# A change to a kernel

A Trainium2 kernel in raw Bass. Each change is traced through the code before it is run; then its result is given, and at the end why.

## The inputs

From the reference program:

~~~python
D_MODEL = 1024
BATCH = 1
SEQ = 512
DEPTH = 2
N_A_LAYERS = DEPTH // 2
N_B_LAYERS = DEPTH - N_A_LAYERS
D_FF = 4 * D_MODEL
NORM_EPS = 1e-6
NEG = -1e30
DIFF_HEAD_DIM = 64
DIFF_HEADS = D_MODEL // (2 * DIFF_HEAD_DIM)
Q_BLOCK = 128
REL_BUCKETS = 32
REL_MAX_DIST = 128
REL_HEADS = 2 * DIFF_HEADS
NSA_HEAD_DIM = 64
NSA_HEADS = D_MODEL // NSA_HEAD_DIM
NSA_KV_HEADS = 4
NSA_GROUP = NSA_HEADS // NSA_KV_HEADS
CMP_LEN = 32
CMP_STRIDE = 16
CMP_HIDDEN = 256
SLC_LEN = 64
SLC_TOPK = 16
SLC_FORCED_LOCAL = 2
FORCE_BONUS = 1e4
WINDOW = 512
NSA_Q_BLOCK = 32
NSA_IN_COLS = NSA_HEADS * NSA_HEAD_DIM + 3 * NSA_HEADS
KV_COLS = 6 * NSA_KV_HEADS * NSA_HEAD_DIM
DEPTH_2 = 1
D_MIX = D_MODEL
SSD_WIDTH = D_MIX // 2
SSD_HEAD_DIM = 64
SSD_HEADS = SSD_WIDTH // SSD_HEAD_DIM
SSD_GROUPS = 2
SSD_STATE = 128
SSD_CONV = 4
SSD_CHUNK = 128
ATTN_WIDTH = D_MIX // 4
ATTN_HEAD_DIM = 64
ATTN_HEADS = ATTN_WIDTH // ATTN_HEAD_DIM
ATTN_BLOCK = 128
CONV_KERNEL = 31
N_EXPERT_GROUPS = 4
def setup_inputs(seed=0):
    out = dict(first_inputs(seed))
    for name, value in second_inputs(seed + 1).items():
        if name != "x":
            out[name + "_2"] = value
    return out
def setup_inputs(seed=0):
    import zlib
    import numpy as np
    out = dict(_drawn_inputs(seed))
    spreads = {}
    factors = {'attn_norm': 4.241,
     'a_subln': 5.806,
     'kv_ada_b': 6.801,
     'kv_norm': 8.0,
     'cmp_pos': 4.323,
     'norm_mix_g_2': 5.763,
     'ssd_conv_b_2': 6.833,
     'ssd_d_2': 64.0,
     'ssd_norm_g_2': 8.0,
     'fox_f_bias_2': 48.872,
     'fox_norm_g_2': 8.0,
     'cm_conv_b_2': 8.0,
     'cm_ln_g_2': 8.0,
     'cm_ln_b_2': 8.0,
     'norm_ffn_g_2': 5.463,
     'b_router_group_2': 8.0,
     'b_router_expert_2': 8.0,
     'final_norm_g_2': 8.287}
    for name, (base, spread) in spreads.items():
        noise = np.random.default_rng([zlib.crc32(name.encode()), seed]).standard_normal(out[name].shape)
        drawn = base * np.exp(spread * noise) if base else spread * noise
        out[name] = __import__('jax').numpy.asarray(drawn.astype(out[name].dtype))
    for name, factor in factors.items():
        out[name] = (out[name] * factor).astype(out[name].dtype)
    return out
~~~

## The kernel

This version passes the check below. Parts that the changes do not touch are left out, as marked.

~~~python
import math
from contextlib import ExitStack
import numpy as np
import concourse.bass as bass
from concourse import mybir
F32 = mybir.dt.float32
I32 = mybir.dt.int32
U32 = mybir.dt.uint32
ACT = mybir.ActivationFunctionType
ALU = mybir.AluOpType
AX = mybir.AxisListType
P = 128
T = 512
NT = T // P
D = 1024
KT = D // P
CH = 4096
RING = 4
EPS = 1e-6
# ... lines 20 to 39 left out
STREAM = {}
def stream_plan():
    at = 0
# ... lines 43 to 49 left out
VEC = {}
def vec_plan():
    at = 0
# ... lines 53 to 67 left out
    at = 0
# ... lines 69 to 77 left out
    def __init__(self, eng, sem, base=0):
        self.eng, self.sem, self.base, self.n = eng, sem, base, 0
    def link(self, ins):
        self.n += 1
        ins.then_inc(self.sem, 1)
        self.eng.wait_ge(self.sem, self.base + self.n)
# ... lines 84 to 92 left out
    def sem(self, name):
        s = self.stack.enter_context(self.nc.semaphore(name))
        self.sems.append(s)
        return s
# ... lines 97 to 102 left out
    at, n = VEC[name]
    return m.vec[0:rows, at:at + n]
def con(m, name, rows=P):
    at, n = CON[name]
# ... lines 107 to 109 left out
def load_stream(m, sp, n0, n1):
    first, count = STREAM["nsa"]
# ... lines 112 to 132 left out
    at, n = STREAM[name]
# ... lines 134 to 142 left out
        last = pe.matmul(out[:, j:j + 1], acc[:, j * P:(j + 1) * P], m.ones[:, 0:1],
                         start=True, stop=True)
    return last
def phase_start(nc, m):
    at, n = STREAM["ada_a"]
    with Phase(nc) as ph:
        sem = ph.sem
        small, consts, xin, sig, chn, acc_ready, row_sum, mod_done, bias_mm, bias_sb, lamc, sqd, summed, rooted, inverse = (
# ... lines 151 to 154 left out
        acc = m.big[:, 0:1024].rearrange("p (b n) -> p b n", b=2)
        lamt = m.big[:, 11000:11000 + 256]
        with nc.Block(no_gpsimd_drain=True) as block:
# ... lines 158 to 185 left out
            def _(dve):
# ... lines 187 to 205 left out
                for i in range(n):
                    chunk, full, v = ring_chunk(m, at + i)
                    dve.wait_ge(full, v)
                    if i >= 2:
                        dve.wait_ge(row_sum, i - 1)
                    accumulate_ada(m, dve, c1, chunk, m.cact, acc[:, i % 2, :], 512).then_inc(acc_ready, 1)
                    dve.wait_ge(acc_ready, i + 1)
                    dve.sem_inc(m.free[(at + i) % RING], 1)
# ... lines 214 to 220 left out
                    if i == n - 1:
                        dve.wait_ge(rooted, 1)
# ... lines 223 to 229 left out
            def _(pe):
# ... lines 231 to 235 left out
                for i in range(n):
                    if i == 2:
                        for k in range(KT):
                            pe.wait_ge(sqd, k + 1)
                            for j in range(NT):
                                last = pe.matmul(m.ps[:, 3 + j, 0:1], m.hT[:, k, j * P:(j + 1) * P], m.ones[:, 0:1],
                                                 start=(k == 0), stop=(k == KT - 1))
                        last.then_inc(summed, 1)
# ... lines 244 to 246 left out
                    sum_rows(m, pe, acc[:, i % 2, :], m.ps[:, 1 + i % 2, 0:4], 4).then_inc(row_sum, 1)
                pe.wait_ge(inverse, 1)
                spread_rows(m, pe, m.ps[:, 7, :], m.st[:, 0:NT])
def inverse_rms_rows(m, pe_done, n, dve, c1, st, sums, width, asked, rooted):
    dve.wait_ge(pe_done, n)
    if len(sums.shape) > len(st.shape):
        c1.link(dve.tensor_reduce(st, sums, AX.X, ALU.add))
        sums = st
    dve.tensor_scalar(st, sums, 1.0 / width, EPS, ALU.mult, ALU.add).then_inc(asked, 1)
    dve.wait_ge(rooted, 1)
# ... lines 257 to 260 left out
def square_sums(m, pe, sq, out):
    for i in range(NT):
        last = pe.matmul(out[:, i:i + 1], sq[:, i * P:(i + 1) * P], m.ones[:, 0:1], start=True, stop=True)
    return last
class Squares:
    def __init__(self, m, first):
        self.acc = m.hT[:, first + 2, :]
        self.last = m.hT[:, first + 1, :]
        self.at = lambda j: self.acc if j == 0 else m.hT[:, first + j % 2, :]
def square_rows(m, act, sq, scale, j, freed, sqd, tile=None):
    f = j if tile is None else tile
    if j >= 3:
        act.wait_ge(freed, j - 2)
    if scale is None:
        act.activation(sq.at(j), m.xT[:, f, :], ACT.Square).then_inc(sqd, 1)
    else:
        act.activation(sq.at(j), m.xT[:, f, :], ACT.Square, scale=scale[:, f:f + 1]).then_inc(sqd, 1)
def add_squares(dve, sq, j, sqd, freed):
    dve.wait_ge(sqd, j + 1)
    if j >= 2:
        dve.wait_ge(freed, j - 1)
    dve.tensor_tensor(sq.acc, sq.acc, sq.at(j), ALU.add).then_inc(freed, 1)
def sum_squares(m, pe, out, parts):
    for i in range(NT):
        for j, (sq, factor) in enumerate(parts):
            ins = pe.matmul(out[:, i:i + 1], sq[:, i * P:(i + 1) * P], factor[:, 0:1], start=(j == 0),
                            stop=(j == len(parts) - 1))
    return ins
def spread_rows(m, pe, out, st):
    for i in range(NT):
        ins = pe.matmul(out[:, i * P:(i + 1) * P], st[:, i:i + 1].to_broadcast([P, P]), con(m, "ident"),
                        start=True, stop=True)
    return ins
def keep_busy(m, pe, bank, n):
    for _ in range(n):
        pe.matmul(m.ps[:, bank, 0:P], con(m, "ident"), con(m, "ident"), start=True, stop=True)
def scale_rows(m, dve, outs, scaled):
    for j, (_, out) in enumerate(outs):
        for k in range(KT):
            dve.scalar_tensor_tensor(out[:, k, :], m.xT[:, k, :], m.gain[:, 8 * j + k:8 * j + k + 1], m.ps[:, 7, :],
                                     ALU.mult, ALU.mult).then_inc(scaled, 1)
def shift_rows(act, outs, scaled, h_ok):
    for j, (shift, out) in enumerate(outs):
        for k in range(KT):
            act.wait_ge(scaled, KT * j + k + 1)
            act.activation(out[:, k, :], out[:, k, :], ACT.Identity, bias=shift[:, k:k + 1]).then_inc(h_ok, 1)
# ... lines 307 to 310 left out
def phase_diff(nc, m):
    at, _ = STREAM["diff"]
# ... lines 313 to 322 left out
    sq = take(9472, 1024).rearrange("p (s t) -> p s t", s=2)
    acc = take(13568, 1024).rearrange("p (s n) -> p s n", s=2)
    st = take(14592, 64)
# ... lines 326 to 335 left out
    with Phase(nc) as ph:
        sem = ph.sem
# ... lines 338 to 343 left out
        with nc.Block(no_gpsimd_drain=True) as block:
# ... lines 345 to 515 left out
            def _(dve):
# ... lines 517 to 521 left out
                def bias(h, i):
# ... lines 523 to 584 left out
def phase_residual(nc, m, name, actT, gate, gains, parts=(), silu=()):
    at, n = STREAM[name]
    sq = Squares(m, 0)
    with Phase(nc) as ph:
        sem = ph.sem
        mm, added, sqd, freed, summed, whole, rooted, inverse = (sem(x) for x in (
# ... lines 591 to 596 left out
        with nc.Block(no_gpsimd_drain=True) as block:
# ... lines 598 to 604 left out
            def _(pe):
                for c in range(2):
                    chunk, full, v = ring_chunk(m, at + c)
# ... lines 608 to 672 left out
def phase_mlp(nc, m, name1, name2, shift, gate, cvec, mod_out, mod_bias, width, gains, inner=None):
# ... lines 674 to 677 left out
    H = T // 2
    PRODUCTS = 7
    at, n = STREAM[name1]
    fills = name1 == "mlp1_b"
    def modulation(dve, n, j0, j1, o, done, total):
        slot = n % RING
# ... lines 684 to 692 left out
    t1, t2, t4 = (quad(oflat, 4 * H * j) for j in range(3))
    s1, s2 = (oflat[:, 3072 + 512 * j:3584 + 512 * j].rearrange("p (k f) -> p k f", k=4) for j in range(2))
    s4 = m.rs[:].rearrange("p (k f) -> p k f", k=4)
    p1, u2, u3, u4 = (m.tmp[:, 1024 + H * j:1024 + H * (j + 1)] for j in range(4))
    bank = dict(P1=0, P6=1, P5=2, P7=3, P2=4, P4=5, P3=6)
    b11, b12, b21, b22 = m.hT[:, 0:4, 0:H], m.hT[:, 0:4, H:T], m.hT[:, 4:8, 0:H], m.hT[:, 4:8, H:T]
    pairs = [(c, q) for c in range(1, 8) for q in range(2)]
    def chunk1(c):
        return (at + 2 * c) % RING, 16 * ((at + 2 * c) // RING + 1)
# ... lines 702 to 705 left out
    with Phase(nc) as ph:
        sem = ph.sem
        mm, relu, cond_in, cond_ok, mod_done, chn, zeroed, hs, h_ok = (sem(s) for s in (
            "mm", "relu", "cond_in", "cond_ok", "mod_done", "chn", "zeroed", "hs", "h_ok"))
        prod, t_ok, t3_ok, s12_ok, s3_ok, s4_ok, p1_ok, u2_ok, u3_ok, u4_ok, c11, c12, c21, c22, flat = (sem(s) for s in (
# ... lines 711 to 713 left out
        with nc.Block(no_gpsimd_drain=True) as block:
# ... lines 715 to 727 left out
            def _(pe):
                def product(name, a, b):
                    out = m.ps[:, bank[name], 0:H]
                    for k in range(4):
                        ins = pe.matmul(out, a[:, k, :], b[:, k, :], start=(k == 0), stop=(k == 3))
                    ins.then_inc(prod, 1)
# ... lines 734 to 737 left out
                chunk, full, v = ring_chunk(m, at)
                pe.wait_ge(full, v)
                w = chunk.rearrange("p (k n) -> p k n", k=8)
# ... lines 741 to 748 left out
                pe.sem_inc(m.free[at % RING], 1)
                pe.wait_ge(t_ok, 1)
                pe.wait_ge(relu, 4)
                pe.wait_ge(cond_ok, 1)
                for i, (c, q) in enumerate(pairs):
                    if q == 0:
                        pe.wait_ge(m.full[chunk1(c)[0]], chunk1(c)[1])
                    a11, a12, a21, a22 = quarters(c, q)
# ... lines 757 to 762 stand in the diff
                    product("P6", s2, t2)
                    if i:
                        pe.wait_ge(u4_ok, i)
                        pe.wait_ge(c22, i)
                    product("P5", s1, t1)
                    if i:
                        pe.wait_ge(u3_ok, i)
                    pe.wait_ge(s3_ok, i + 1)
                    pe.wait_ge(t3_ok, 1)
                    product("P7", a21, b12)
                    if i:
                        pe.wait_ge(c11, i)
                    product("P2", a12, b21)
                    if i:
                        pe.wait_ge(c21, i)
                    product("P4", a22, t4)
                    if i:
# ... lines 780 to 788 stand in the diff
                    part = hid[:, f, h * H:(h + 1) * H]
                    act.activation(part, part, ACT.Relu).then_inc(flat, 1)
                    act.wait_ge(flat, n)
                    act.activation(part, part, ACT.Square)
                shift_rows(act, outs, hs, h_ok)
                act.wait_ge(cond_in, 1)
# ... lines 795 to 800 left out
                for i, (c, q) in enumerate(pairs):
                    f, g = 4 * c + q, 4 * c + 2 + q
                    act.wait_ge(prod, PRODUCTS * i + 1)
                    if i:
                        act.wait_ge(c11, i)
                    act.activation(p1, m.ps[:, bank["P1"], 0:H], ACT.Copy).then_inc(p1_ok, 1)
# ... lines 807 to 815 left out
            def _(dve):
                c1 = Chain(dve, chn)
                def sums_a(c, q):
                    a11, a12, a21, a22 = quarters(c, q)
                    if q == 0:
                        dve.wait_ge(m.full[chunk1(c)[0]], chunk1(c)[1])
                    c1.link(dve.tensor_tensor(s1, a21, a22, ALU.add))
                    dve.tensor_tensor(s2, s1, a11, ALU.subtract).then_inc(s12_ok, 1)
                    dve.tensor_tensor(a21, a11, a21, ALU.subtract).then_inc(s3_ok, 1)
                def sums_b(c, q, i):
                    dve.wait_ge(s12_ok, i + 1)
                    dve.tensor_tensor(s4, quarters(c, q)[1], s2, ALU.subtract).then_inc(s4_ok, 1)
# ... lines 828 to 833 left out
                dve.tensor_tensor(t4, b21, t2, ALU.subtract).then_inc(t_ok, 1)
                sums_a(*pairs[0])
                sums_b(*pairs[0], 0)
# ... lines 837 to 840 left out
                dve.tensor_tensor(b12, b22, b12, ALU.subtract).then_inc(t3_ok, 1)
                for i, (c, q) in enumerate(pairs):
                    f, g = 4 * c + q, 4 * c + 2 + q
                    ps = lambda name: m.ps[:, bank[name], 0:H]
                    done = PRODUCTS * i
                    dve.wait_ge(p1_ok, i + 1)
                    dve.wait_ge(prod, done + 2)
                    dve.tensor_tensor(u2, p1, ps("P6"), ALU.add).then_inc(u2_ok, 1)
                    dve.wait_ge(u2_ok, i + 1)
                    dve.wait_ge(prod, done + 3)
                    dve.tensor_tensor(u4, u2, ps("P5"), ALU.add).then_inc(u4_ok, 1)
                    dve.wait_ge(prod, done + 4)
                    dve.tensor_tensor(u3, u2, ps("P7"), ALU.add).then_inc(u3_ok, 1)
                    dve.wait_ge(u3_ok, i + 1)
                    dve.tensor_tensor(hid[:, g, H:T], u3, ps("P5"), ALU.add).then_inc(c22, 1)
                    if i + 1 < len(pairs):
                        sums_a(*pairs[i + 1])
                    dve.wait_ge(prod, done + 5)
                    dve.tensor_tensor(hid[:, f, 0:H], p1, ps("P2"), ALU.add).then_inc(c11, 1)
                    ada(c, 2 * q, 2 * q + 1)
                    dve.wait_ge(prod, done + 6)
                    dve.tensor_tensor(hid[:, g, 0:H], u3, ps("P4"), ALU.add).then_inc(c21, 1)
                    dve.wait_ge(prod, done + 7)
                    dve.wait_ge(u4_ok, i + 1)
                    dve.tensor_tensor(hid[:, f, H:T], u4, ps("P3"), ALU.add).then_inc(c12, 1)
                    if i + 1 < len(pairs):
                        sums_b(*pairs[i + 1], i + 1)
                    ada(c, 2 * q + 1, 2 * q + 2)
                dve.wait_ge(mod_done, 8 * tiles)
                dve.tensor_tensor(mod_out[:, 0:8 * tiles], mod_out[:, 0:8 * tiles], mod_bias[:, 0:8 * tiles], ALU.add)
    at2, n2 = STREAM[name2]
    sq1, sq2 = Squares(m, 0), Squares(m, 3)
    steps = [(half, c, k) for half in range(2) for c in range(4) for k in range(4)]
    order = [4 * half + j for half in range(2) for j in (2, 3, 0, 1)]
# ... lines 875 to 880 stand in the diff
        w = m.ring[:, chunk2(half, c)[0], :].rearrange("p (k n) -> p k n", k=8)
        return w[:, k, 0:256], w[:, 4 + k, 0:256], w[:, k, 256:512], w[:, 4 + k, 256:512]
    def row_quarters(c, k):
        return hid[:, 8 * c + k, 0:H], hid[:, 8 * c + k, H:T], hid[:, 8 * c + 4 + k, 0:H], hid[:, 8 * c + 4 + k, H:T]
    def sums_of(s):
        return [oflat[:, 1536 * (s % 2) + 256 * j:1536 * (s % 2) + 256 * (j + 1)] for j in range(6)]
    with Phase(nc) as ph:
        sem = ph.sem
# ... lines 889 to 894 stand in the diff
        with nc.Block(no_gpsimd_drain=True) as block:
            @block.sync
            def _(sp):
# ... lines 898 to 982 stand in the diff
                c1 = Chain(dve, chn)
                def sums(s):
                    half, c, k = steps[s]
                    a11, a12, a21, a22 = weight_quarters(half, c, k)
                    b11, b12, b21, b22 = row_quarters(c, k)
                    s1, s2, s4, t1, t2, t4 = sums_of(s)
# ... lines 989 to 995 stand in the diff
                    if half == 0:
                        c1.link(dve.tensor_tensor(t1, b12, b11, ALU.subtract))
                        dve.tensor_tensor(t2, b22, t1, ALU.subtract).then_inc(st12_ok, 1)
                        dve.tensor_tensor(a21, a11, a21, ALU.subtract).then_inc(chn, 1)
                        c1.n += 1
                        dve.tensor_tensor(b12, b22, b12, ALU.subtract).then_inc(st3_ok, 1)
                    else:
                        c1.link(dve.tensor_tensor(t2, b11, b12, ALU.add))
                        dve.tensor_tensor(t1, b22, t2, ALU.subtract).then_inc(st12_ok, 1)
                        dve.tensor_tensor(a21, a11, a21, ALU.subtract).then_inc(st3_ok, 1)
                    dve.wait_ge(st12_ok, s + 1)
                    c1.link(dve.tensor_tensor(s4, a12, s2, ALU.subtract))
                    dve.tensor_tensor(t4, b21, t2, ALU.subtract).then_inc(st4_ok, 1)
                def joined(f, h):
                    for q in range(2):
                        x = m.xT[:, f + q, h * H:(h + 1) * H]
                        ins = dve.scalar_tensor_tensor(x, cres[:, q * H:(q + 1) * H], gate[:, f + q:f + q + 1], x, ALU.mult, ALU.add)
                        c1.n += 1
                        ins.then_inc(chn, 1)
                        if f % 4 == 2 and h == 0 or f % 4 == 0 and h == 1:
                            dve.wait_ge(chn, c1.n)
                            dve.sem_inc(added, 1)
# ... lines 1018 to 1055 stand in the diff
                        sums(s + 1)
                    i = 4 * half + c
# ... lines 1058 to 1067 stand in the diff
                    g = m.gain[:, 8 * j:8 * j + 8]
                    ins = dve.scalar_tensor_tensor(g, scale, 1.0, gain, ALU.add, ALU.mult)
# ... lines 1070 to 1081 stand in the diff
                    dve.wait_ge(rooted, 2)
                    dve.reciprocal(m.st[:, NT:2 * NT], m.st[:, NT:2 * NT])
def phase_cmp(nc, m):
    at, _ = STREAM["cmp"]
    b = m.big
    hkv = m.hkv
# ... lines 1088 to 1091 left out
    with Phase(nc) as ph:
        sem = ph.sem
        kv, split, posd, fc, zeroed, act1, kc, vc, gl, done, hs, h_ok = (sem(s) for s in (
            "kv", "split", "posd", "fc", "zeroed", "act1", "kc", "vc", "gl", "done", "hs", "h_ok"))
# ... lines 1096 to 1103 left out
        with nc.Block(no_gpsimd_drain=True) as block:
# ... lines 1105 to 1113 left out
            def _(pe):
                chunk, full, v = ring_chunk(m, at)
                pe.wait_ge(full, v)
                keep_busy(m, pe, 5, 7)
                w = chunk.rearrange("p (k n) -> p k n", k=8)
# ... lines 1119 to 1132 left out
                pe.sem_inc(m.free[at % RING], 1)
                pe.wait_ge(split, 16)
                for s in range(2):
                    chunk, full, v = ring_chunk(m, at + 1 + s)
                    pe.wait_ge(full, v)
# ... lines 1138 to 1145 left out
                    pe.sem_inc(m.free[(at + 1 + s) % RING], 1)
# ... lines 1147 to 1193 left out
def phase_nsa(nc, m):
    at, _ = STREAM["nsa"]
# ... lines 1196 to 1204 left out
    slot = lambda j: m.ring[:, (at + j) % RING, 1024:1024 + 2560].rearrange("p (h n) -> p h n", h=2)
# ... lines 1206 to 1222 left out
    bank = lambda i, h: 2 * (i % 2) + h
# ... lines 1224 to 1226 left out
    with Phase(nc) as ph:
        sem = ph.sem
# ... lines 1229 to 1235 left out
        with nc.Block(no_gpsimd_drain=True) as block:
# ... lines 1237 to 1438 left out
            def _(dve):
# ... lines 1440 to 1445 left out
                def bias(n, which):
# ... lines 1447 to 1459 left out
                def scale(n):
# ... lines 1461 to 1514 left out
    at = 0
# ... lines 1516 to 1523 left out
    at, n = MIX[name]
    return m.big[:, at:at + n]
def phase_mix(nc, m):
    at, _ = STREAM["mix"]
# ... lines 1528 to 1574 left out
    steps = [(g, c) for g in range(2) for c in range(NT)]
    early = lambda n: sum(1 for g, c in steps[:n + 1] if c < NT - 1)
    late = lambda n: sum(1 for g, c in steps[:n + 1] if c)
    with Phase(nc) as ph:
        sem = ph.sem
# ... lines 1580 to 1583 left out
        xt, rb, er_ok, msk, dexp, xd, bt, btc, cbt, cpr, mready, yd, st, stn, fin = (sem(s) for s in (
            "xt", "rb", "er_ok", "msk", "dexp", "xd", "bt", "btc", "cbt", "cpr", "mready", "yd", "st", "stn", "fin"))
        nbs, nbc, score, biased, fexp, inv, scaled, tr, tr_a, tr_d, pv, o_sb = (sem(s) for s in (
            "nbs", "nbc", "score", "biased", "fexp", "inv", "scaled", "tr", "tr_a", "tr_d", "pv", "o_sb"))
        tz, zd, zo, mean_in, cent, sqd, paired, stat, rooted = (sem(s) for s in (
# ... lines 1589 to 1593 left out
        with nc.Block(no_gpsimd_drain=True) as block:
# ... lines 1595 to 1602 left out
            def _(pe):
                def piece(n, k0, k1):
                    c, j = n // 4 + 1, n % 4
                    chunk, full, val = ring_chunk(m, at + c)
# ... lines 1607 to 1649 left out
                def products(n):
                    g, c = steps[n]
                    cols = slice(c * P, (c + 1) * P)
                    pe.matmul(m.ps[:, 6, 0:P], xbc[:, 4 + g, cols], xbc[:, 6 + g, cols], start=True, stop=True).then_inc(cbt, 1)
                def outputs(n):
                    g, c = steps[n]
                    pe.wait_ge(mready, n + 1)
                    if n == 0:
                        pe.wait_ge(ev_a, 10)
                    if n == NT:
                        pe.wait_ge(fin, 2)
                    if c:
                        pe.wait_ge(cpr, late(n))
                        pe.wait_ge(stn, early(n - 1))
                    for r2 in range(2):
                        for part in range(2 if c else 1):
                            for r in (2 * r2, 2 * r2 + 1):
                                o = 64 * (r % 2)
                                lhs = prev[:, g, r * HD:(r + 1) * HD] if part else xdt[:, n % 2, r * HD:(r + 1) * HD]
                                rhs = hn(er[:, n % 2, :])[:, r, :] if part else hn(dm[:, n % 2, :])[:, r, :]
                                last = pe.matmul(m.ps[o:o + 64, 2 + r2, c * P:(c + 1) * P], lhs, rhs,
                                                 start=(part == 0), stop=(part == 1 or c == 0))
                    last.then_inc(yd, 1)
# ... lines 1673 to 1726 left out
                chunk, full, val = ring_chunk(m, at)
# ... lines 1728 to 1916 left out
            def _(dve):
# ... lines 1918 to 1975 left out
                def bias(n, which):
# ... lines 1977 to 1984 left out
                def scale(n):
# ... lines 1986 to 2134 left out
def phase_route(nc, m):
    rows = m.big[:, 8192:12288].rearrange("p (i n) -> p i n", i=NT)
    s = m.tmp
    at = [0]
# ... lines 2139 to 2146 left out
    both = take(NT * EXPERTS).rearrange("p (i n) -> p i n", i=NT)
# ... lines 2148 to 2153 left out
    first = take(NT)
# ... lines 2155 to 2170 left out
    with Phase(nc) as ph:
        sem = ph.sem
# ... lines 2173 to 2179 left out
        with nc.Block(no_gpsimd_drain=True) as block:
            @block.tensor
            def _(pe):
# ... lines 2183 to 2203 left out
                whole = both.rearrange("p i n -> p (i n)")
# ... lines 2205 to 2259 left out
            def _(dve):
# ... lines 2261 to 2265 left out
                bias = m.vec[:, VEC["b_rg"][0]:VEC["b_rg"][0] + 36]
# ... lines 2267 to 2347 left out
                slot = sc[:, 6:8, :].rearrange("p j i -> p (j i)")
# ... lines 2349 to 2389 left out
def phase_experts(nc, m):
# ... lines 2391 to 2400 left out
    last = BLOCKS - 1
    yrows = [bufs[j].rearrange("p (i n) -> p i n", i=NT) for j in range(2)]
    with Phase(nc) as ph:
        sem = ph.sem
# ... lines 2405 to 2413 left out
        with nc.Block(no_gpsimd_drain=True) as block:
# ... lines 2415 to 2446 left out
            def _(pe):
                def product(kind, t, outs, left, k, width):
                    own = weights(kind, t)
                    for c, out in enumerate(outs):
                        for h, i in enumerate(own):
                            a, z = (0, P) if len(own) == 1 else (64 * h, 64 * h + 64)
                            ins = pe.matmul(out[a:z, :], left[:, k * P + a:k * P + z],
                                            bufs[i % WBUF][:, k * width + c * 512:k * width + (c + 1) * 512],
                                            start=(k == 0), stop=(k == (KT if width == 512 else 4) - 1))
                    return ins
# ... lines 2457 to 2500 left out
                for h, done in enumerate((ya, yb)):
                    pe.wait_ge(done, BLOCKS)
# ... lines 2503 to 2506 left out
            def _(act):
# ... lines 2508 to 2516 left out
                act.sem_inc(xa, 1)
# ... lines 2518 to 2527 left out
                tail.squares(act, joined, 0)
            @block.vector
            def _(dve):
# ... lines 2531 to 2534 left out
                def product(t):
                    s = t % 2
                    dve.wait_ge(u_ok, t + 1)
                    dve.wait_ge(sil, t + 1)
                    dve.tensor_tensor(hid[:, s, :], hid[:, s, :], m.ps[:, 3 + 2 * s, :], ALU.mult).then_inc(hid_ok, 1)
                def tile_turned(t):
                    if 1 <= t <= KT:
                        dve.wait_ge(turned, t)
                        dve.tensor_copy(m.xT[:, t - 1, :], m.ps[:, 1, :]).then_inc(kept, 1)
                def rows_out(t):
                    s = t % 2
                    dve.wait_ge(dn, t + 1)
                    if 2 <= t:
                        dve.wait_ge(yo[s], 16 * (t // 2))
                    for h, done in enumerate((ya, yb)):
                        dve.scalar_tensor_tensor(y[:, s, h * 512:(h + 1) * 512], m.ps[:, 6 + h, :],
                                                 m.wt[:, PLACES[t]:PLACES[t] + 1], gate_rows(m)[:, h * 512:(h + 1) * 512],
                                                 ALU.mult, ALU.mult).then_inc(done, 1)
                dve.sem_inc(xd, 1)
                product(0)
# ... lines 2555 to 2559 left out
                for t in range(last - 1):
                    product(t + 1)
                    tile_turned(t)
                    if t + 2 < last:
                        x_half(t + 2)
                    rows_out(t)
# ... lines 2566 to 2577 stand in the diff
                        add_rows(m, dve, i, h).then_inc(joined, 1)
                        if h and i:
                            tail.scaled(dve, i - 1, 0)
                tail.scaled(dve, NT - 1, 0)
def gathered_rows(m):
    return m.big[:, 8192:10240].rearrange("p (s n) -> p s n", s=2)
# ... lines 2584 to 2586 left out
def gate_rows(m):
    at = CON["tri_ones"][0]
    return m.con[:, at:at + D]
def final_gain(m):
    return m.big[:, 8192 + D * ((BLOCKS - 2) % 2):8192 + D * ((BLOCKS - 2) % 2) + D]
def token_rows(m, i):
    return m.xT[:, :, i * P:(i + 1) * P]
def add_rows(m, dve, i, h):
    own = m.xT[:, 4 * h:4 * h + 4, i * P:(i + 1) * P]
    return dve.tensor_tensor(own, own, m.ps[:, 2 * i + h, :].rearrange("p (k q) -> p k q", k=4), ALU.add)
class FinalNorm:
    def __init__(self, m, sem):
        self.m = m
        self.squared, self.rooted, self.inverse, self.ready = (sem(x) for x in ("squared", "rooted", "inverse", "ready"))
        self.out = m.ring[:, (N_STREAM + 1) % RING, :].rearrange("p (i n) -> p i n", i=NT)
    def root_table(self, act):
        act.activation(self.m.st[:, 4:5], self.m.st[:, 4:5], ACT.Sqrt)
    def squares(self, act, joined, before):
        m = self.m
        for i in range(NT):
            act.wait_ge(joined, before + NT + i + 1)
            act.activation(m.tmp[:, D:2 * D].rearrange("p (k q) -> p k q", k=KT), token_rows(m, i), ACT.Square,
                           accum_out=m.st[:, i:i + 1]).then_inc(self.squared, 1)
            act.wait_ge(self.squared, i + 1)
            act.activation(m.st[:, i:i + 1], m.st[:, i:i + 1], ACT.Sqrt, bias=m.eps[:, 0:1], scale=1.0 / D
                           ).then_inc(self.rooted, 1)
    def scaled(self, dve, i, again):
        m = self.m
        dve.wait_ge(self.rooted, i + 1)
# ... lines 2616 to 2633 left out
        sem = ph.sem
# ... lines 2635 to 2739 left out
def build(nc, A, out=None, upto=99, debug=None):
# ... lines 2741 to 2744 left out
    m.d_xt = nc.dram_tensor("token_rows", (T, D), F32).ap()
# ... lines 2746 to 2751 left out
    with ExitStack() as ctx:
        sb = lambda name, shape, dt=F32: ctx.enter_context(nc.sbuf_tensor(name, shape, dt))
        m.xT = sb("xT", [P, KT, T])
# ... lines 2755 to 2757 left out
        m.tmp = sb("tmp", [P, 2048])
# ... lines 2759 to 2761 left out
        m.ones = sb("ones", [P, P])
        m.eps = sb("eps", [P, P])
        m.eps2 = sb("eps2", [P, 1])
# ... lines 2765 to 2778 left out
        m.xin = [ctx.enter_context(nc.semaphore(f"xin{j}")) for j in range(2)]
# ... lines 2780 to 2787 left out
        m.order = sb("order", [P, EXPERTS], I32)
# ... lines 2789 to 2791 left out
        m.st = sb("st", [P, 32])
# ... lines 2793 to 2797 left out
        m.ps = ctx.enter_context(nc.psum_tensor("ps", [P, 8, 512], F32))
        m.full = [ctx.enter_context(nc.semaphore(f"full{i}")) for i in range(RING)]
        m.free = [ctx.enter_context(nc.semaphore(f"free{i}")) for i in range(RING)]
        steps = [
# ... lines 2802 to 2850 left out
    I = {k: np.asarray(v) for k, v in I.items()}
# ... lines 2852 to 2882 left out
        at, n = VEC[name]
# ... lines 2884 to 2920 left out
        at, n = CON[name]
# ... lines 2922 to 2933 left out
    half = BUCKETS // 2
# ... lines 2935 to 2969 left out
~~~

## The check

Each version is built for the chip and then run in the instruction-level simulator with its race detector on. The run must end, and the outputs must be finite and agree with the reference within bounds. A version can fail by a data race, a semaphore race, a deadlock, NaN or inf, wrong values, a read of memory that it has not written, or a refusal by the build. The simulator fills memory that was never written with NaN and refuses most reads of bytes that still belong to an earlier tile.

## Change 1, to the kernel above

~~~diff
--- before.py
+++ after.py
@@ -757,6 +757,9 @@
                     if i:
                         pe.wait_ge(p1_ok, i)
                     product("P1", a11, b11)
+                    if i and q == 0:
+                        pe.wait_ge(prod, PRODUCTS * i)
+                        pe.sem_inc(m.free[chunk1(c - 1)[0]], 1)
                     pe.wait_ge(s12_ok, i + 1)
                     if i:
                         pe.wait_ge(u2_ok, i)
@@ -780,9 +783,8 @@
                         pe.wait_ge(c12, i)
                     pe.wait_ge(s4_ok, i + 1)
                     product("P3", s4, b22)
-                    if q == 1:
-                        pe.wait_ge(prod, PRODUCTS * (i + 1))
-                        pe.sem_inc(m.free[chunk1(c)[0]], 1)
+                pe.wait_ge(prod, PRODUCTS * len(pairs))
+                pe.sem_inc(m.free[chunk1(7)[0]], 1)
             @block.scalar
             def _(act):
                 def squared(f, h, n):
@@ -875,6 +877,7 @@
     flat_h = m.hT[:].rearrange("p k t -> p (k t)")
     v1, v2, v3, v4 = oflat[:, 3072:3584], oflat[:, 3584:4096], flat_h[:, 3072:3584], flat_h[:, 3584:4096]
     cres = m.rs[:]
+    inner2 = m.tmp[:, 1024:1032]
     def chunk2(half, c):
         return (at2 + 2 * (4 * half + c)) % RING, 16 * ((at2 + 2 * (4 * half + c)) // RING + 1)
     def weight_quarters(half, c, k):
@@ -889,6 +892,7 @@
         added, mod_done, chn, sqd, freed, sqd2, freed2, summed, whole, rooted, inverse = (
             sem(s) for s in ("added", "mod_done", "chn", "sqd", "freed", "sqd2",
                              "freed2", "summed", "whole", "rooted", "inverse"))
+        summed2 = sem("summed2")
         prod, st12_ok, st3_ok, st4_ok, p1_ok, u2_ok, u4_ok, u3_ok, c22_ok, c11_ok, c21_ok, c12_ok, scaled = (
             sem(s) for s in ("prod", "st12_ok", "st3_ok", "st4_ok", "p1_ok", "u2_ok", "u4_ok", "u3_ok", "c22_ok", "c11_ok",
                              "c21_ok", "c12_ok", "scaled"))
@@ -898,85 +902,92 @@
                 prefetch(m, sp, name2)
             @block.tensor
             def _(pe):
-                for s, (half, c, k) in enumerate(steps):
+                def products(s, names):
+                    half, c, k = steps[s]
                     first, final = c == 0 and k == 0, c == 3 and k == 3
-                    def product(name, a, b):
+                    a11, a12, a21, a22 = weight_quarters(half, c, k)
+                    b11, b12, b21, b22 = row_quarters(c, k)
+                    s1, s2, s4, t1, t2, t4 = sums_of(s)
+                    of = dict(P1=(a11, b11), P2=(a12, b21), P3=(s4, b22), P4=(a22, t4), P5=(s1, t1), P6=(s2, t2), P7=(a21, b12))
+                    for name in names:
+                        if name == "P6":
+                            pe.wait_ge(st12_ok, s + 1)
+                        if name == "P7":
+                            pe.wait_ge(st3_ok, s + 1)
+                        if name == "P4":
+                            pe.wait_ge(st4_ok, s + 1)
+                        if first and half:
+                            for taken in dict(P1=[p1_ok], P6=[u2_ok], P5=[u4_ok, c22_ok], P7=[u3_ok], P2=[c11_ok], P4=[c21_ok],
+                                              P3=[c12_ok])[name]:
+                                pe.wait_ge(taken, 1)
+                        a, b = of[name]
                         for q in range(2):
                             ins = pe.matmul(m.ps[:, bank[name], q * H:(q + 1) * H], a[:, q * P:(q + 1) * P], b,
                                             start=(first and q == 0), stop=(final and q == 1))
                         ins.then_inc(prod, 1)
-                    slot, v = chunk2(half, c)
+                def released(chunk):
+                    pe.wait_ge(prod, PRODUCTS * 4 * (chunk + 1))
+                    pe.sem_inc(m.free[chunk2(chunk // 4, chunk % 4)[0]], 1)
+                pe.wait_ge(m.full[chunk2(0, 0)[0]], chunk2(0, 0)[1])
+                for s in (0, 1):
+                    products(s, ["P1", "P2"])
+                for s in (0, 1):
+                    products(s, ["P6", "P5", "P7", "P4", "P3"])
+                for s in range(2, len(steps) - 2):
+                    half, c, k = steps[s]
                     if k == 0:
-                        pe.wait_ge(m.full[slot], v)
-                    a11, a12, a21, a22 = weight_quarters(half, c, k)
-                    b11, b12, b21, b22 = row_quarters(c, k)
-                    s1, s2, s4, t1, t2, t4 = sums_of(s)
-                    if first and half:
-                        pe.wait_ge(p1_ok, 1)
-                    product("P1", a11, b11)
-                    if s == 0:
-                        product("P2", a12, b21)
-                    if first and half:
-                        pe.wait_ge(u2_ok, 1)
-                    pe.wait_ge(st12_ok, s + 1)
-                    product("P6", s2, t2)
-                    if first and half:
-                        pe.wait_ge(u4_ok, 1)
-                        pe.wait_ge(c22_ok, 1)
-                    product("P5", s1, t1)
-                    if first and half:
-                        pe.wait_ge(u3_ok, 1)
-                    pe.wait_ge(st3_ok, s + 1)
-                    product("P7", a21, b12)
-                    if first and half:
-                        pe.wait_ge(c11_ok, 1)
-                    if s:
-                        product("P2", a12, b21)
-                    if first and half:
-                        pe.wait_ge(c21_ok, 1)
-                    pe.wait_ge(st4_ok, s + 1)
-                    product("P4", a22, t4)
-                    if first and half:
-                        pe.wait_ge(c12_ok, 1)
-                    product("P3", s4, b22)
-                    if k == 3:
-                        pe.wait_ge(prod, PRODUCTS * (s + 1))
-                        pe.sem_inc(m.free[slot], 1)
-                pe.wait_ge(added, 6)
-                pe.wait_ge(freed, 6)
-                if inner is None:
-                    sum_squares(m, pe, m.ps[:, 1, 0:NT], [(sq1.acc, m.ones)])
-                    pe.wait_ge(sqd, 8)
-                    sum_squares(m, pe, m.ps[:, 1, NT:2 * NT], [(sq1.last, m.ones)]).then_inc(summed, 1)
-                else:
-                    pe.wait_ge(freed2, 6)
-                    sum_squares(m, pe, m.ps[:, 1, 0:NT], [(sq2.acc, m.ones), (sq1.acc, m.eps)])
-                    sum_squares(m, pe, m.ps[:, 2, 0:NT], [(sq1.acc, m.ones)])
-                    pe.wait_ge(sqd, 8)
-                    pe.wait_ge(sqd2, 8)
-                    sum_squares(m, pe, m.ps[:, 1, NT:2 * NT], [(sq2.last, m.ones), (sq1.last, m.eps)]).then_inc(summed, 1)
-                    sum_squares(m, pe, m.ps[:, 2, NT:2 * NT], [(sq1.last, m.ones)]).then_inc(summed, 1)
+                        pe.wait_ge(m.full[chunk2(half, c)[0]], chunk2(half, c)[1])
+                    products(s, ["P1"])
+                    if k == 0:
+                        released(s // 4 - 1)
+                    products(s, ["P6", "P5", "P7", "P2", "P4", "P3"])
+                for name in ("P1", "P6", "P5", "P7", "P2", "P4", "P3"):
+                    for s in (len(steps) - 2, len(steps) - 1):
+                        products(s, [name])
+                def token_sums(out, sq, start, stop):
+                    for i in range(NT):
+                        ins = pe.matmul(out[:, i:i + 1], sq[:, i * P:(i + 1) * P], m.ones[:, 0:1],
+                                        start=(start and i == 0), stop=(stop and i == NT - 1))
+                    return ins
+                pe.wait_ge(u4_ok, 2)
+                pe.wait_ge(freed, 3)
+                token_sums(m.ps[:, 1, 0:NT], sq1.acc, True, False)
+                if inner is not None:
+                    pe.wait_ge(c22_ok, 2)
+                    pe.wait_ge(freed2, 3)
+                    token_sums(m.ps[:, 2, 0:NT], sq2.acc, True, False)
+                released(7)
+                keep_busy(m, pe, 3, 4)
+                for j in range(4, 8):
+                    pe.wait_ge(sqd, j + 1)
+                    token_sums(m.ps[:, 1, 0:NT], sq1.at(j), False, j == 7).then_inc(summed, 1)
+                    if inner is not None:
+                        pe.wait_ge(sqd2, j + 1)
+                        token_sums(m.ps[:, 2, 0:NT], sq2.at(j), False, j == 7).then_inc(summed2, 1)
                 keep_busy(m, pe, 3, 3)
                 pe.wait_ge(inverse, 1)
                 spread_rows(m, pe, m.ps[:, 7, :], m.st[:, 0:NT])
             @block.scalar
             def _(act):
                 for half in range(2):
-                    act.wait_ge(prod, PRODUCTS * (16 * half + 15) + 1)
+                    act.wait_ge(prod, PRODUCTS * 30 + 2 if half else PRODUCTS * 15 + 1)
                     if half:
                         act.wait_ge(c21_ok, 1)
                     act.activation(v1, m.ps[:, bank["P1"], :], ACT.Copy).then_inc(p1_ok, 1)
                     for j in range(4 * half, 4 * half + 4):
                         act.wait_ge(added, j + 1)
-                        if inner is not None:
+                        if j >= 6:
+                            act.wait_ge(summed, j - 5)
+                        if inner is not None and j < 6:
                             square_rows(m, act, sq2, inner, j, freed2, sqd2, order[j])
                         square_rows(m, act, sq1, None, j, freed, sqd, order[j])
-                act.wait_ge(whole, 1)
-                bias = m.eps[:, 0:1] if inner is None else m.eps2[:]
-                act.activation(m.st[:, 0:NT], m.st[:, 0:NT], ACT.Sqrt, bias=bias, scale=1.0 / D).then_inc(rooted, 1)
-                if inner is not None:
-                    act.wait_ge(whole, 2)
-                    act.activation(m.st[:, NT:2 * NT], m.st[:, NT:2 * NT], ACT.Sqrt, bias=m.eps[:, 0:1], scale=1.0 / D
+                if inner is None:
+                    act.wait_ge(summed, 4)
+                    act.activation(m.st[:, 0:NT], m.ps[:, 1, 0:NT], ACT.Sqrt, bias=m.eps[:, 0:1], scale=1.0 / D).then_inc(rooted, 1)
+                else:
+                    act.wait_ge(whole, 1)
+                    act.activation(m.st[:, 0:NT], m.st[:, 0:NT], ACT.Sqrt, bias=m.eps2[:], scale=1.0 / D).then_inc(rooted, 1)
+                    act.activation(m.st[:, NT:2 * NT], m.ps[:, 1, 0:NT], ACT.Sqrt, bias=m.eps[:, 0:1], scale=1.0 / D
                                    ).then_inc(rooted, 1)
             @block.vector
             def _(dve):
@@ -989,7 +1000,7 @@
                     if k == 0:
                         dve.wait_ge(m.full[chunk2(half, c)[0]], chunk2(half, c)[1])
                     if s >= 2:
-                        dve.wait_ge(prod, PRODUCTS * (s - 1))
+                        dve.wait_ge(prod, PRODUCTS * (s - 1) + (2 if s == 2 else 0))
                     c1.link(dve.tensor_tensor(s1, a21, a22, ALU.add))
                     dve.tensor_tensor(s2, s1, a11, ALU.subtract).then_inc(chn, 1)
                     c1.n += 1
@@ -1018,38 +1029,39 @@
                     dve.wait_ge(chn, c1.n)
                 def outputs(half):
                     ps = lambda name: m.ps[:, bank[name], :]
-                    done = PRODUCTS * (16 * half + 15)
+                    done = (lambda n: PRODUCTS * 15 + n) if half == 0 else (lambda n: PRODUCTS * 30 + 2 * n)
                     f = 4 * half
                     dve.wait_ge(p1_ok, half + 1)
-                    dve.wait_ge(prod, done + 2)
+                    dve.wait_ge(prod, done(2))
                     dve.tensor_tensor(v2, v1, ps("P6"), ALU.add).then_inc(u2_ok, 1)
                     dve.wait_ge(u2_ok, half + 1)
-                    dve.wait_ge(prod, done + 3)
+                    dve.wait_ge(prod, done(3))
                     dve.tensor_tensor(v4, v2, ps("P5"), ALU.add).then_inc(u4_ok, 1)
-                    dve.wait_ge(prod, done + 4)
+                    dve.wait_ge(prod, done(4))
                     dve.tensor_tensor(v3, v2, ps("P7"), ALU.add).then_inc(u3_ok, 1)
                     dve.wait_ge(u3_ok, half + 1)
                     dve.tensor_tensor(cres, v3, ps("P5"), ALU.add).then_inc(c22_ok, 1)
                     dve.wait_ge(c22_ok, half + 1)
                     joined(f + 2, 1)
-                    dve.wait_ge(prod, done + 5)
+                    dve.wait_ge(prod, done(5))
                     dve.tensor_tensor(cres, v1, ps("P2"), ALU.add).then_inc(c11_ok, 1)
                     dve.wait_ge(c11_ok, half + 1)
                     joined(f, 0)
-                    dve.wait_ge(prod, done + 6)
+                    dve.wait_ge(prod, done(6))
                     dve.tensor_tensor(cres, v3, ps("P4"), ALU.add).then_inc(c21_ok, 1)
                     dve.wait_ge(c21_ok, half + 1)
                     joined(f + 2, 0)
-                    dve.wait_ge(prod, done + 7)
+                    dve.wait_ge(prod, done(7))
                     dve.wait_ge(u4_ok, half + 1)
                     dve.tensor_tensor(cres, v4, ps("P3"), ALU.add).then_inc(c12_ok, 1)
                     dve.wait_ge(c12_ok, half + 1)
                     joined(f, 1)
                 def squares(j):
-                    if 1 <= j <= 6:
-                        add_squares(dve, sq1, j, sqd, freed)
-                        if inner is not None:
-                            add_squares(dve, sq2, j, sqd2, freed2)
+                    add_squares(dve, sq1, j, sqd, freed)
+                    if inner is not None:
+                        add_squares(dve, sq2, j, sqd2, freed2)
+                if inner is not None:
+                    c1.link(dve.tensor_tensor(inner2, inner, inner, ALU.mult))
                 sums(0)
                 for s, (half, c, k) in enumerate(steps):
                     if s + 1 < len(steps):
@@ -1058,10 +1070,15 @@
                     modulation(dve, at2 + 2 * i + 1, k, k + 1, tiles * (8 + i), mod_done, tiles * (i + 1))
                     if half and c == 0 and k < 3:
                         squares(k + 1)
-                    if c == 3 and k == 3:
-                        outputs(half)
-                for j in range(4, 7):
-                    squares(j)
+                    if s == 15:
+                        outputs(0)
+                outputs(1)
+                if inner is not None:
+                    for j in (6, 7):
+                        f = order[j]
+                        dve.wait_ge(summed2, j - 5)
+                        dve.scalar_tensor_tensor(sq2.at(j), m.xT[:, f, :], inner2[:, f:f + 1], m.xT[:, f, :], ALU.mult, ALU.mult
+                                                 ).then_inc(sqd2, 1)
                 o, z = 8 * tiles, 16 * tiles
                 c1.link(dve.tensor_tensor(mod_out[:, o:z], mod_out[:, o:z], mod_bias[:, o:z], ALU.add))
                 for j, (gain, scale) in enumerate(gains):
@@ -1070,12 +1087,11 @@
                     if inner is not None:
                         c1.link(ins)
                         dve.tensor_tensor(g, g, inner, ALU.mult)
-                halves = lambda b: m.ps[:, b, 0:2 * NT].rearrange("p (j i) -> p i j", j=2)
-                dve.wait_ge(summed, 1)
-                dve.tensor_reduce(m.st[:, 0:NT], halves(1), AX.X, ALU.add).then_inc(whole, 1)
                 if inner is not None:
-                    dve.wait_ge(summed, 2)
-                    dve.tensor_reduce(m.st[:, NT:2 * NT], halves(2), AX.X, ALU.add).then_inc(whole, 1)
+                    dve.wait_ge(summed, 4)
+                    dve.wait_ge(summed2, 4)
+                    c1.link(dve.tensor_scalar(m.st[:, 0:NT], m.ps[:, 1, 0:NT], EPS, None, ALU.mult))
+                    dve.tensor_tensor(m.st[:, 0:NT], m.st[:, 0:NT], m.ps[:, 2, 0:NT], ALU.add).then_inc(whole, 1)
                 dve.wait_ge(rooted, 1)
                 dve.reciprocal(m.st[:, 0:NT], m.st[:, 0:NT]).then_inc(inverse, 1)
                 if inner is not None:
@@ -2566,12 +2582,13 @@
                 rows_out(last - 1)
                 x_half(last)
                 product(last)
-                for i in range(NT):
+                for n in range(2 * NT):
+                    if n == 5:
+                        rows_out(last)
+                    i, j = divmod(n, 2)
                     dve.wait_ge(yin[i], 32)
-                    for j in range(2):
-                        c1.link(dve.tensor_tensor(token_rows(m, i), token_rows(m, i), yrows[j][:, i, :].rearrange(
-                            "p (k q) -> p k q", k=KT), ALU.add))
-                rows_out(last)
+                    c1.link(dve.tensor_tensor(token_rows(m, i), token_rows(m, i), yrows[j][:, i, :].rearrange(
+                        "p (k q) -> p k q", k=KT), ALU.add))
                 for h in range(2):
                     for i in range(NT):
                         dve.wait_ge(loose, NT * h + i + 1)
~~~

### Trace

1. Hunks in order.
 - mlp1 PE, two hunks: the release of `m.free[chunk1(c)]` moves from after P3 of q=1 to after P1 of the next chunk, with a last release after the loop.
 - mlp2 names: `inner2 = m.tmp[:, 1024:1032]` and semaphore `summed2`.
 - mlp2 PE: `products(s, names)`, steps 0/1 and 30/31 interleaved, `released`, `token_sums` into banks 1 and 2, `keep_busy` on bank 3.
 - mlp2 ACT: v1 threshold, a `summed` wait for j >= 6, sq2 squares only for j < 6, roots read from PSUM.
 - mlp2 DVE: threshold of `sums`, `done`, `squares` only for j = 1..3, sq2 squares 6 and 7, `whole` rebuilt.
 - experts DVE: the yrows additions are split into eight trips, `rows_out(last)` at n = 5.

2. mlp1 release. `pairs` runs c = 1..7, q = 0..1. At c=2, i=2, the wait is prod >= 14 and chunk 1 is freed; at c=7, i=12, prod >= 84 frees chunk 6; the tail waits for 98 and frees chunk 7. Each of chunks 1 to 7 is freed once. Does the later release starve a load? The load of chunk c+1 takes the slot of chunk c-1 (stride 2, RING 4), which is freed at the start of c after P1. P1 there needs only chunk c and `p1_ok`, so no cycle forms. DVE reads of the freed chunk precede `s4_ok` and `s3_ok`, on which earlier products waited.

3. mlp2 product counts. `steps` has 2*4*4 = 32 entries. Steps 0 and 1: P1 and P2 give prod 4, step 0's other five give 9, step 1's give 14. Steps 2 to 29 add 7 each and end at 210. Steps 30 and 31 alternate, P1 at 212, P6 at 214, P5 216, P7 218, P2 220, P4 222, P3 224.
 - `outputs(0)` runs with 105 + n, in the order P1, P6, P5, P7, P2, P4, P3: it matches step 15.
 - `outputs(1)` uses 210 + 2n: P6 at 214, P3 at 224. The ACT threshold `PRODUCTS * 30 + 2` is 212. All match.

4. Scratch reuse in `sums`. s=2 overwrites set 0 and needs all of step 0: 7 + 2 = 9, exact. s=3 needs 14, s=4 needs 21, s=31 needs 210. Sets of 30 and 31 differ (s % 2). Early P1 and P2 read a11, b11, a12, b21, none of which `sums` rewrites (it rewrites a21 and b12). In each bank step 0 still comes before step 1, so the start flag comes first.

5. Releases in mlp2. At s=4, `released(0)` waits for prod >= 28; 29 have been issued by then. At s=16 `released(3)` waits for 112 with 113 issued, after P1 waited for `p1_ok` 1. `released(7)` waits for 224. The counts are reachable.

6. Square counts, the removed block. The former code had `squares` for j = 1..6: three in half 1 with c == 0, and `for j in range(4, 7): squares(j)` at the end. That last loop is removed. What is left is `if half and c == 0 and k < 3: squares(k + 1)`, so j = 1, 2, 3. Only `add_squares` increments `freed`, so `freed` goes 1, 2, 3 and stops.
 Who waits for more? `square_rows` is unchanged and has `if j >= 3: act.wait_ge(freed, j - 2)`. The ACT loop calls it with `sq1, None, j, freed, sqd, order[j]` for j up to 7.
 - j=3: freed >= 1. j=4: freed >= 2. j=5: freed >= 3, met.
 - j=6: the new `act.wait_ge(summed, 1)`, then freed >= 4, which nothing ever meets.
 The new `summed` wait is added to the old one and does not replace it.

7. Is another increment of `freed` possible? It is one of the phase's own semaphores; within this phase it goes only to PE's `wait_ge(freed, 3)`, to `square_rows` and to `add_squares`. `freed2` is separate: sq2 goes through `square_rows` only up to j=5 and needs 3, which is reached. So the guard on sq2 is consistent and the one on sq1 is not.

8. Consequence. ACT stops before square 6. PE then stops at `pe.wait_ge(sqd, 7)`, since `sqd` ends at 6. `summed` reaches 2, not 4. With `inner` None, ACT's later `summed >= 4` is behind the stop; DVE waits for `rooted`. With `inner`, DVE waits for `summed` 4. PE never gets `inverse`. The stop does not depend on timing or on the value of `inner`.

9. PSUM of the tail. Bank 1 is last read by u2, and `u4_ok` 2 follows `u2_ok` 2. Bank 2 is guarded by `c22_ok` 2. `keep_busy(m, pe, 3, 4)` writes bank 3, which DVE reads in `u3`. With `inner` given, `c22_ok` 2 covers that read, because c22 waits for `u3_ok`. With `inner` None, PE holds only `u4_ok` 2, `freed` 3 and prod 224; u3 comes after u4 on DVE and no printed line orders it before the write. In time, P2, P4 and P3 of two steps lie between, so overlap is unlikely, though the order is not enforced. The PSUM rule of the Trainium skill asks for a guard by bank, and this path lacks one. Which call has `inner` None, and which is first, is in omitted lines.

10. Other new reads. `inner2` is linked before use, and mlp1's p1 in those columns belongs to an earlier block; whether `modulation` touches those columns is in omitted lines. ACT reading bank 1 is legal for that engine. DVE's sq2 squares 6 and 7 wait for `summed2` 1 and 2, counted at j = 4 and 5, the last readers of the same tiles.

11. Experts. n = 0..7 covers i = n // 2, j = n % 2, each with `yin[i]` >= 32; the rows are the same and `rows_out(last)` still runs once, at n = 5. Whether the load of a later `yin[i]` depends on that output is in omitted lines; as blocks before `last` are already written, no printed line makes it so.

12. Ranking. The stop at freed >= 4 is certain on every schedule and in the first call of this phase. The bank 3 access is unordered only in the call without `inner`, and might be reported first if that call comes first. The forecast is a hang in mlp2, ACT at square 6.

Verdict before the run: it deadlocks (chance of passing: 3 in 100).

### Result

The version failed with a data race.

~~~text
PsumBankConflict: PSUM bank conflict (core 0): PE WRITE(ps) and the earlier DVE READ(ps) both use PSUM bank 3, partitions 0-31, and nothing orders them: the earlier instruction is DVE instruction #874 and engine PE is only synchronized with DVE instructions through #873.
Prior Instruction I-4889 : DVE TensorTensor wait:S[prod]>=218 out=[dt.float32@hT_set+3072:[[4096, 128], [1, 512]]] in=[dt.float32@oT_set+3584:[[4096, 128], [1, 512]], dt.float32@ps_set+1536:[[4096, 128], [1, 512]]] op=AluOpType.add  update:S[u3_ok]++1
Current Instruction I-4305 :  PE Matmult out=[dt.float32@ps_set+1536:[[4096, 128], [1, 128]]] in=[dt.float32@con_set:[[2205, 128], [1, 128]], dt.float32@con_set:[[2205, 128], [1, 128]]] start_tensor_calc=True stop_tensor_calc=True tile_size=(128, 128) tile_position=(0, 0) 
~~~

## Trying a fix

Step 9 found it: DVE #874 is second-half u3 (`prod` >= 218), unordered before `keep_busy(m, pe, 3, 4)`; PE must wait for `u3_ok` 2. Step 6's `freed` stop also needs mending. Moreover, nothing orders DVE's first `sqd2` increment after ACT's sixth, so it is made to wait for that.

~~~diff
--- before.py
+++ after.py
@@ -958,4 +958,5 @@
                     token_sums(m.ps[:, 2, 0:NT], sq2.acc, True, False)
                 released(7)
+                pe.wait_ge(u3_ok, 2)
                 keep_busy(m, pe, 3, 4)
                 for j in range(4, 8):
@@ -981,5 +982,8 @@
                         if inner is not None and j < 6:
                             square_rows(m, act, sq2, inner, j, freed2, sqd2, order[j])
-                        square_rows(m, act, sq1, None, j, freed, sqd, order[j])
+                        if j < 6:
+                            square_rows(m, act, sq1, None, j, freed, sqd, order[j])
+                        else:
+                            act.activation(sq1.at(j), m.xT[:, order[j], :], ACT.Square).then_inc(sqd, 1)
                 if inner is None:
                     act.wait_ge(summed, 4)
@@ -1078,4 +1082,5 @@
                         f = order[j]
                         dve.wait_ge(summed2, j - 5)
+                        dve.wait_ge(sqd2, j)
                         dve.scalar_tensor_tensor(sq2.at(j), m.xT[:, f, :], inner2[:, f:f + 1], m.xT[:, f, :], ALU.mult, ALU.mult
                                                  ).then_inc(sqd2, 1)
~~~

`u3_ok` 2 orders the bank 3 read before PE's write. Squares 6 and 7 wait only for `summed` 1 and 2, after PE read tiles 4 and 5, so `sqd` reaches 8. `sqd2` counts six ACT increments before DVE's two. All new waits have reachable counts. The remaining risk is an omitted use of `inner2`'s columns or a hidden fault in the experts phase. Chance of passing: 83 in 100.

The patched version passed the check.

The run confirms that the patched version ends with correct outputs and no reported race; it was not run on a chip. The patch cures the bank conflict, since the filler on bank 3 now comes after u3. "Squares 6 and 7 wait only for `summed` 1 and 2" is false: sq1's also wait for `added`, and sq2's for `summed2` and `sqd2`.

## Why change 1 failed

The deciding rule is in the Trainium skill's PSUM page: a TensorE write and a VectorE read of one bank and quadrant need an order. The earlier kernel's `keep_busy(m, pe, 3, 3)` stood behind `pe.wait_ge(added, 6)`, which half 1 reaches only after u3.

A chip could be harmed: if DVE is late, `u4_ok` releases PE while u3 still reads. That page says the hardware does not arbitrate, raises an error and can give wrong data. No run shows such an overlap.

The trace in hindsight. Step 9 found the exact pair. Step 12 went wrong in ranking it below the hang as "unordered only in the call without `inner`", after step 9 had judged that "overlap is unlikely". The detector judges order, not timing, so a missing order counts on any schedule.

Program order also put the race first within such a call: four `keep_busy` matmuls stand before the loop whose `pe.wait_ge(sqd, j + 1)` would stop PE at sqd 7. Step 8 shows that stop but did not place it after `keep_busy`. Which kind of call runs first was an honest doubt; the message implies the one with `inner` None.

The hang of step 6 recounts correctly. It was not seen in a run, since the race was reported first. The patched version lacks it: squares 6 and 7 of sq1 bypass `square_rows` and keep the `summed` wait.

Step 10 checked which tiles DVE's squares 6 and 7 may overwrite, but not their increments of `sqd2`. `summed2` 1 follows only `sqd2` 5, so no printed line puts ACT's sixth increment before DVE's first. DVE's first is not ordered after PE's wait for `sqd2` 6 either. The tile that PE reads there is covered all the same: PE waits for `sqd` 6 just before, and ACT makes that increment after its sixth sq2 square.

To carry over. When a filler matmul moves ahead of a removed wait, list every read and write of its PSUM bank by another engine on each branch, and find the wait that orders each against the filler. Rank an unordered pair by program order on its engine, not by how unlikely the overlap seems. When a second engine takes over a semaphore's increments, check each wait that does not count them: they must be ordered after that wait, or after the increments that it counts, unless an earlier wait of the same engine already covers those, as PE's wait for `sqd` 6 does here.
